# A change to a kernel

A Trainium2 kernel in Tile for eight cores. Each change is traced through the code before it is run; then its result is given, and at the end why.

## The inputs

From the reference program:

~~~python
D_MODEL = 1024
BATCH = 1
SEQ = 1024
DEPTH = 2
CHUNK = 64
N_A = max(1, DEPTH // 2)
N_B = DEPTH - N_A
GDN_HEADS = 8
GDN_HEAD_DIM = 128
GDN_WIDTH = GDN_HEADS * GDN_HEAD_DIM
CONV_WIDTH = 4
SB_HEADS = 16
SB_HEAD_DIM = 64
SB_WIDTH = SB_HEADS * SB_HEAD_DIM
Q_BLOCK = 128
EPS = 1e-6
kernel_name = "yoco_gdn_stickbreaking_trunk"
_drawn_inputs = setup_float32
def setup_float32(seed: int = 0) -> dict:
    key = jax.random.key(0)
    ks = jax.random.split(key, 24)
    D = D_MODEL
    nrm = lambda k, shape, s: jax.random.normal(k, shape, jnp.float32) * s
    dt = jnp.exp(jax.random.uniform(ks[8], (N_A, GDN_HEADS), minval=np.log(1e-3), maxval=np.log(1e-1)))
    return {
        "x": nrm(ks[0], (BATCH, SEQ, D), 1.0),
        "c": nrm(ks[1], (BATCH, D), 1.0),
        "norm_g": 1.0 + nrm(ks[2], (DEPTH, D), 0.02),
        "w_ada": nrm(ks[3], (DEPTH, D, 3 * D), 0.5 * D ** -0.5),
        "b_ada": nrm(ks[4], (DEPTH, 3 * D), 0.02),
        "w_in_a": nrm(ks[5], (N_A, D, 4 * GDN_WIDTH + 2 * GDN_HEADS), D ** -0.5),
        "conv_w_a": nrm(ks[6], (N_A, CONV_WIDTH, 3 * GDN_WIDTH), CONV_WIDTH ** -0.5),
        "a_log_a": jnp.log(jax.random.uniform(ks[7], (N_A, GDN_HEADS), minval=1.0, maxval=16.0)),
        "dt_bias_a": dt + jnp.log(-jnp.expm1(-dt)),
        "o_gain_a": 1.0 + nrm(ks[9], (N_A, GDN_HEAD_DIM), 0.02),
        "w_out_a": nrm(ks[10], (N_A, GDN_WIDTH, D), GDN_WIDTH ** -0.5),
        "kv_norm_g": 1.0 + nrm(ks[11], (D,), 0.02),
        "w_ada_kv": nrm(ks[12], (D, 2 * D), 0.5 * D ** -0.5),
        "b_ada_kv": nrm(ks[13], (2 * D,), 0.02),
        "w_kv": nrm(ks[14], (D, 2 * SB_WIDTH), D ** -0.5),
        "k_gain": 1.0 + nrm(ks[15], (SB_HEAD_DIM,), 0.02),
        "w_in_b": nrm(ks[16], (N_B, D, 2 * SB_WIDTH), D ** -0.5),
        "q_gain_b": 1.0 + nrm(ks[17], (N_B, SB_HEAD_DIM), 0.02),
        "w_out_b": nrm(ks[18], (N_B, SB_WIDTH, D), SB_WIDTH ** -0.5),
    }
def setup_float32(seed=0):
    import zlib
    import numpy as np
    out = dict(_drawn_inputs(seed))
    spreads = {}
    factors = {'norm_g': 7.725,
     'b_ada': 2.929,
     'o_gain_a': 8.0,
     'kv_norm_g': 8.0,
     'b_ada_kv': 8.0,
     'k_gain': 8.0,
     'q_gain_b': 8.0}
    for name, (base, spread) in spreads.items():
        noise = np.random.default_rng([zlib.crc32(name.encode()), seed]).standard_normal(out[name].shape)
        drawn = base * np.exp(spread * noise) if base else spread * noise
        out[name] = __import__('jax').numpy.asarray(drawn.astype(out[name].dtype))
    for name, factor in factors.items():
        out[name] = (out[name] * factor).astype(out[name].dtype)
    return out
def setup_inputs():
    return {k: jnp.asarray(v).astype(jnp.bfloat16) for k, v in setup_float32(0).items()}
~~~

## The kernel

This version passes the check below. Parts that the changes do not touch are left out, as marked.

~~~python
from concourse import mybir
import concourse.bass as bass
from concourse.libnrt import get_dma_mask_from_physical
from concourse.replica_groups import PhysicalAddress, logical_to_physical_core_id
ACT = mybir.ActivationFunctionType
OP = mybir.AluOpType
AX = mybir.AxisListType
ET_ = mybir.EngineType
BF = mybir.dt.bfloat16
HF = mybir.dt.float16
F32 = mybir.dt.float32
G8 = [list(range(8))]
AXES = ("core_a", "core_b", "hbm")
def input_shard_spec():
    return {
        "w_ada": (None, None, AXES),
        "w_ada_kv": (None, AXES),
        "a_log_a": (None, AXES),
        "dt_bias_a": (None, AXES),
    }
def kernel(tc, ins, outs):
    nc = tc.nc
    with tc.manual_schedule(engines={ET_.PE, ET_.SP, ET_.Pool, ET_.DVE, ET_.Activation}):
        body(tc, nc, ins, outs)
def phys_of(arm, rank):
    chip = arm.logical - arm.logical % 8
    return logical_to_physical_core_id(chip + rank, arm.node_id_4, trn_type="TRN2")
def to_root(arm, rank):
    return PhysicalAddress.from_phys(phys_of(arm, rank), node_id=arm.node_id_4)
def engines_of(arm, rank):
    return get_dma_mask_from_physical(int(arm) % 128, phys_of(arm, rank))
def arrivals(arm):
    here = phys_of(arm, 0)
    return sum(bin(get_dma_mask_from_physical(phys_of(arm, r), here)).count("1") for r in range(8))
def run_interleaved(main, fill, n=1):
    for _ in main:
        for _ in range(n):
            next(fill, None)
    for _ in fill:
        pass
def body(tc, nc, ins, outs):
    V, S, P, T, Y = nc.vector, nc.scalar, nc.gpsimd, nc.tensor, nc.sync
    out = outs[0]
    pools = {}
    def open_pool(name, **kw):
        cm = tc.sbuf_pool(name=name, **kw)
        pools[name] = cm
        return cm.__enter__()
    def close_pool(name):
        pools.pop(name).__exit__(None, None, None)
    sb = open_pool("sb", bufs=1)
    wk = open_pool("wk", bufs=2)
# ... lines 53 to 55 left out
    def bank(dt=F32, n=None):
        return pp.tile([128, n or (512 if dt == F32 else 1024)], dt, name="b", tag="b")
    def t_(shape, dt, name, tag=None, pool=None, at=None):
        if at is None:
            return (pool or sb).tile(shape, dt, name=name, tag=tag or name)
        return pa.tile(shape, dt, name=name, tag=tag or name, offset=at)
    def flat(ap):
        return ap.rearrange("p a b -> p (a b)")
    def after(ins_, dep, reason):
        tc.add_manual_dep(ins_.ins, dep.ins.name, mybir.DependencyInfo(mybir.DependencyClass.Sync, mybir.DependencyReason.DATA), reason=reason)
    O_X = 0
    O_H = O_X + 16384
    O_W = O_H + 16384
    O_A0 = O_W + 8256
    O_PRE = O_A0 + 6144
    O_ACT = O_PRE + 6336
    O_DG = O_ACT + 6144
    O_ET = O_DG + 3072
    O_M1 = O_ET + 4096
    O_STG = O_M1 + 10240
    O_G0 = O_STG + 6144
    O_TH = O_G0 + 2048
    x = ins["x"]
    def rows(ap):
        return ap.rearrange("(a b) -> a b", b=128)
    RC = t_([8, 128], BF, "RC", at=O_PRE + 4096)
    Y.dma_start(out=RC[:], in_=rows(ins["c"][0, :]))
# ... lines 83 to 92 left out
    def load_x(i):
        return Y.dma_start(out=xt[i][:], in_=x[0, 128 * i : 128 * i + 128, :])
    for i in range(4):
        load_x(i)
    zer = t_([128, 512], BF, "zer", at=O_PRE + 2048 * 3)
    V.memset(zer[:], 0.0)
    def warm(n, w=512, src=None):
        wb = bank()
        z = zer if src is None else src
        for _ in range(n):
            T.matmul(wb[:, 0:w], lhsT=z[:, 0:128], rhs=z[:, 0:w], start=True, stop=True)
# ... lines 104 to 109 left out
    P.affine_select(out=idn[:], in_=idn[:], pattern=[[-1, 128]], compare_op=OP.not_equal, fill=1.0, base=0, channel_multiplier=1)
# ... lines 111 to 116 left out
    U = t_([128, 128], BF, "U")
    P.affine_select(out=U[:], in_=ones[:], pattern=[[1, 128]], compare_op=OP.is_ge, fill=0.0, base=0, channel_multiplier=-1)
    NU = t_([128, 128], BF, "NU")
    P.tensor_scalar(NU[:], U[:], -1.0, None, OP.mult)
    SU = t_([128, 128], HF, "SU")
    P.affine_select(out=SU[:], in_=ones[:], pattern=[[1, 128]], compare_op=OP.is_ge, fill=0.0, base=-1, channel_multiplier=-1)
    z1 = wk.tile([128, 128], BF, name="dgt", tag="dgt", bufs=4)
    P.memset(z1[:], 0.0)
    mpos = t_([128, 128], BF, "mpos")
    P.affine_select(out=mpos[:], in_=z1[:], pattern=[[1, 128]], compare_op=OP.is_ge, fill=1e30, base=0, channel_multiplier=-1)
    mkeep = t_([128, 128], BF, "mkeep")
    P.affine_select(out=mkeep[:], in_=z1[:], pattern=[[-1, 128]], compare_op=OP.is_ge, fill=-1e9, base=-1, channel_multiplier=1)
    masks = {}
    def make_mask(b_):
        m = wk.tile([128, 64], HF, name="mw", tag="mw")
        n2 = 64 // b_
        P.memset(m[:], 1.0)
        mv = m[:].rearrange("p (g j) -> p g j", j=b_)
        P.affine_select(out=mv, in_=mv, pattern=[[-2 * b_, n2], [0, b_]], compare_op=OP.is_ge, fill=0.0, base=-b_, channel_multiplier=1)
        P.affine_select(out=mv, in_=mv, pattern=[[2 * b_, n2], [0, b_]], compare_op=OP.is_ge, fill=0.0, base=2 * b_ - 1, channel_multiplier=-1)
        m4 = t_([128, 256], HF, f"mm{b_}")
        P.tensor_copy(m4[:].rearrange("p (a b) -> p a b", a=4), m[:].unsqueeze(1).to_broadcast([128, 4, 64]))
        masks[b_] = m4
# ... lines 140 to 150 left out
    LV = (1, 2, 4, 8, 16, 32, 64)
# ... lines 152 to 157 left out
    dt32 = t_([128, 2], F32, "dt32")
    xs = [t_([128, 1024], HF, f"xs{i}", at=O_STG + 2048 * i if i < 3 else O_M1 + 2048 * (i - 3)) for i in range(8)]
    def rsqrt_(o, i_, scale):
        n = i_.shape[1]
        P.tensor_scalar(o, i_, scale, 1e-6, OP.mult, OP.add)
        P.tensor_tensor(o, o, mhalf[:, 0:n], OP.pow)
# ... lines 164 to 176 left out
    def behind(d, dep=None):
        after(d, trig0 if dep is None else dep, "behind a send")
    for i in range(4, 8):
        behind(load_x(i), rs_op)
# ... lines 181 to 183 left out
    RCW = t_([12, 128], BF, "RCW")
    cw = ins["conv_w_a"][0, :, :]
    for qi in (1, 0, 2):
        behind(Y.dma_start(out=RCW[4 * qi : 4 * qi + 4, :], in_=cw[:, bass.ds(pid * 128 + 1024 * qi, 128)]))
    dtf = t_([128, 2], BF, "sc2")
    behind(Y.dma_start(out=dtf[:, 0:1], in_=ins["a_log_a"][0:1, 0:1].to_broadcast([128, 1])))
# ... lines 190 to 200 left out
    rsx = mod0[:, :, 3]
    m0 = t_([128, 24], F32, "m0")
    sc0 = t_([128, 8], F32, "sc0")
    def scale_x(i, eng):
        if eng is S:
            S.activation(xs[i][:], xt[i][:], ACT.Copy, scale=mod0[:, i, 3:4])
            return
        eng.tensor_scalar(xs[i][:], xt[i][:], mod0[:, i, 3:4], None, OP.mult)
    for b_ in LV:
        make_mask(b_)
    scale_x(0, V)
    scale_x(1, S)
    scale_x(2, V)
    V.tensor_tensor(m0[:].rearrange("p (r j) -> p r j", j=3), mod0[:, :, 0:3], RT0[:, 0:24].rearrange("p (r j) -> p r j", j=3), OP.add)
    V.scalar_tensor_tensor(sc0[:], m0[:, 8:16], 1.0, RT0[:, 24:32], OP.add, OP.mult)
    scale_x(4, V)
    scale_x(3, S)
    hT = [[t_([128, 512], HF, f"hT{k}_{hh}", at=O_H + 8192 * hh + 1024 * k) for k in range(8)] for hh in range(2)]
    def trans_x(hh):
        bs = [bank(HF) for _ in range(4)]
        for i in range(4):
            for k in range(8):
                c0 = 512 * (k % 2) + 128 * i
                T.transpose(bs[k // 2][:, c0 : c0 + 128], xs[4 * hh + i][:, 128 * k : 128 * k + 128], idh[:])
            if hh == 0:
                warm(1)
        return bs
    def evac_x(hh, b, g, eng):
        for k in (2 * g, 2 * g + 1):
            src = b[:, 512 * (k % 2) : 512 * (k % 2) + 512]
            if eng is S:
                S.activation(hT[hh][k][:], src, ACT.Identity, scale=sc0[:, k : k + 1], bias=m0[:, k : k + 1])
            else:
                V.tensor_scalar(hT[hh][k][:], src, sc0[:, k : k + 1], m0[:, k : k + 1], OP.mult, OP.add)
    bx0 = trans_x(0)
    evac_x(0, bx0[0], 0, S)
# ... lines 237 to 245 left out
    RTC = t_([128, 12], F32, "RTC")
# ... lines 247 to 254 left out
    R = t_([64, 128], BF, "R")
# ... lines 256 to 268 left out
    dcv = [t_([128, 4, 128], HF, f"dcv{q}", at=O_DG + 1024 * q) for q in range(3)]
    def taps(q):
        for j in range(4):
            P.tensor_scalar(dcv[q][:, j, :], idn[:], RTC[:, 4 * q + j : 4 * q + j + 1], None, OP.mult)
    taps(1)
    gates = [t_([128, 1024], HF, "gate0", at=O_G0)]
    def gate_gen(gi, mm, eng):
        for hh in range(2):
            b = bank()
            for i in range(4):
                k = 4 * hh + i
                dgt = wk.tile([128, 128], HF, name="dgt", tag="dgt", bufs=4)
                eng.tensor_scalar(dgt[:], idn[:], mm[:, 16 + k : 17 + k], None, OP.mult)
                T.matmul(b[:, 128 * i : 128 * i + 128], lhsT=ones[:], rhs=dgt[:], start=True, stop=True)
            S.copy(gates[gi][:, 512 * hh : 512 * hh + 512], b[:])
            yield
    Xs, XTs = [], []
    for h in range(2):
        for nm, l in (("X", Xs), ("XT", XTs)):
            t = t_([128, 4, 128], HF, f"{nm}s{h}", at=O_X + 12288 + 2048 * (nm == "X") + 1024 * h)
            V.tensor_copy(t[:], idh[:].unsqueeze(1).to_broadcast([128, 4, 128]))
            l.append(t)
    pre = [[t_([128, 515], HF, f"pre{qi}_{hh}", at=O_PRE + 1056 * (3 * hh + qi)) for qi in range(3)] for hh in range(2)]
    act = [[t_([128, 512], HF, f"act{qi}_{hh}", at=O_ACT + 1024 * (3 * hh + qi)) for qi in range(3)] for hh in range(2)]
    for q in range(3):
        V.memset(pre[0][q][:, 0:3], 0.0)
    zs = t_([128, 8, 128], HF, "zs", at=O_A0 + 4096)
    zab = t_([128, 8, 2], F32, "zab")
    zbanks = {}
    def th_tile(n=512):
        return wk.tile([128, n], F32, name="th", tag="th")
    def zab_proj(hh):
        for i2 in range(2):
            b = bank()
            for i in range(2):
                c0 = 128 * (2 * i2 + i)
                for k in range(8):
                    T.matmul(b[:, 130 * i : 130 * i + 130], lhsT=hT[hh][k][:, c0 : c0 + 128], rhs=wz[:, k, :], start=(k == 0), stop=(k == 7))
            b3 = b[:, 0:260].rearrange("p (a c) -> p a c", c=130)
            t0 = 4 * hh + 2 * i2
            V.tensor_copy(zab[:, t0 : t0 + 2, :], b3[:, :, 128:130])
            zbanks[t0] = b3
    def zsilu(t0):
        b3 = zbanks.pop(t0)[:, :, 0:128]
        th = th_tile(256)
        t3 = th[:].rearrange("p (a c) -> p a c", a=2)
        S.activation(t3, b3, ACT.Tanh, scale=0.5)
        V.scalar_tensor_tensor(zs[:, t0 : t0 + 2, :], t3, 1.0, b3, OP.add, OP.mult)
    def proj(hh, qi, eng):
        b = bank()
        for k in range(8):
            T.matmul(b[:], lhsT=wq3[qi][:, k, :], rhs=hT[hh][k][:], start=(k == 0), stop=(k == 7))
            if k % 2 == 1:
                yield
        (S.copy if eng is S else V.tensor_copy)(pre[hh][qi][:, 3:515], b[:])
        if hh == 0:
            P.tensor_copy(pre[1][qi][:, 0:3], pre[0][qi][:, 512:515])
    def conv(hh, qi):
        b = bank()
        for j in range(4):
            T.matmul(b[:], lhsT=dcv[qi][:, j, :], rhs=pre[hh][qi][:, j : j + 512], start=(j == 0), stop=(j == 3))
            if j % 2 == 1:
                yield
        th = th_tile()
        S.activation(th[:], b[:], ACT.Tanh, scale=0.5)
        yield
        V.scalar_tensor_tensor(act[hh][qi][:], th[:], 1.0, b[:], OP.add, OP.mult)
    def run(g):
        for _ in g:
            pass
    beta = t_([128, 8], F32, "beta")
    ya = t_([128, 8], F32, "ya")
    zab_proj(0)
    zsilu(0)
    zsilu(2)
    run(proj(0, 1, S))
    gg = gate_gen(0, m0, P)
    zab_proj(1)
    S.activation(ya[:], zab[:, :, 1], ACT.Softplus, bias=dt32[:, 1:2])
    ghi = t_([128, 8], BF, "ghi")
    V.tensor_scalar(ghi[:], ya[:], ea[:, 0:1], None, OP.mult)
    glo = t_([128, 8], BF, "glo")
    V.scalar_tensor_tensor(glo[:], ya[:], ea[:, 0:1], ghi[:], OP.mult, OP.subtract)
    S.activation(beta[:], zab[:, :, 0], ACT.Tanh, scale=0.5)
    P.tensor_scalar(beta[:], beta[:], 0.5, 0.5, OP.mult, OP.add)
    k1 = proj(1, 1, V)
    run(k1)
    k0c = conv(0, 1)
    run(k0c)
    b = bank()
    T.matmul(b[:, 0:8], lhsT=U[:], rhs=ghi[:], start=True, stop=False)
    T.matmul(b[:, 0:8], lhsT=U[:], rhs=glo[:], start=False, stop=True)
    T.matmul(b[:, 8:16], lhsT=ones[:], rhs=ghi[:], start=True, stop=False)
    T.matmul(b[:, 8:16], lhsT=ones[:], rhs=glo[:], start=False, stop=True)
    eg2 = t_([128, 16], F32, "eg2")
    S.activation(eg2[:], b[:, 0:16], ACT.Exp, scale=-1.0)
    eg, egl = eg2[:, 0:8], eg2[:, 8:16]
    gc = t_([128, 8], F32, "gc")
    V.tensor_copy(gc[:], b[:, 0:8])
    kd0 = t_([128, 8], F32, "kd0")
    V.tensor_sub(kd0[:], gc[:], b[:, 8:16])
    S.activation(kd0[:], kd0[:], ACT.Exp)
    ET = [t_([128, 4, 128], HF, f"ET{h}", at=O_ET + 1024 * h) for h in range(2)]
    ETs = [t_([128, 4, 128], HF, f"ETs{h}", at=O_ET + 2048 + 1024 * h) for h in range(2)]
    def decay(h):
        b = bank()
        for i in range(4):
            n = 4 * h + i
            o = b[:, 128 * i : 128 * i + 128]
            hi, lo = ghi[:, n : n + 1].to_broadcast([128, 128]), glo[:, n : n + 1].to_broadcast([128, 128])
            T.matmul(o, lhsT=hi, rhs=U[:], start=True, stop=False)
            T.matmul(o, lhsT=lo, rhs=U[:], start=False, stop=False)
            T.matmul(o, lhsT=NU[:], rhs=hi, start=False, stop=False)
            T.matmul(o, lhsT=NU[:], rhs=lo, start=False, stop=False)
            T.matmul(o, lhsT=idn[:], rhs=mpos[:], start=False, stop=True)
        S.activation(flat(ET[h][:]), b[:], ACT.Exp, scale=-1.0)
        V.tensor_tensor(ETs[h][:], ET[h][:], SU[:].unsqueeze(1).to_broadcast([128, 4, 128]), OP.mult)
    decay(0)
    next(gg, None)
    next(gg, None)
    next(gg, None)
    taps(0)
    taps(2)
    k1c = conv(1, 1)
    run(k1c)
    ss = t_([128, 16], F32, "ss")
    nb2 = t_([128, 8], F32, "nb2")
    rk = t_([128, 8], F32, "rk")
    ik = t_([128, 8], F32, "ik")
    brk = t_([128, 8], F32, "brk")
    nbrk = t_([128, 8], F32, "nbrk")
    kd = t_([128, 8], F32, "kd")
    HT = {}
    for j, nm in enumerate(("NT", "ke", "kdec", "Qd", "attT", "dM")):
        HT[nm] = [t_([128, 4, 128], HF, f"{nm}{h}", at=O_X + 2048 * j + 1024 * h) for h in range(2)]
    HT["vb"] = [t_([128, 4, 128], HF, f"vb{h}", at=O_A0 + 1024 * h) for h in range(2)]
    for j, nm in enumerate(("u", "wn", "MT", "QT", "og")):
        HT[nm] = [t_([128, 4, 128], HF, f"{nm}{h}", at=O_H + 2048 * j + 1024 * h) for h in range(2)]
    Sb = [t_([128, 128], HF, f"Sb{n}", at=O_A0 + 2048 + 256 * n) for n in range(8)]
    ogT = t_([128, 8, 128], HF, "ogT", at=O_PRE)
    so = t_([128, 8], F32, "so")
    e2 = t_([128, 8], F32, "e2")
    fr = t_([128, 8], F32, "fr")
    RT = t_([128, 64], F32, "RT")
    def bc(ap, n=4):
        return ap.unsqueeze(2).to_broadcast([128, n, 128])
    def v4(b):
        return b[:, 0:512].rearrange("p (a b) -> p a b", a=4)
    def sumsq(h, qi, eng):
        a_ = act[h][qi]
        sq = wk.tile([128, 512], HF, name="sq", tag="sq")
        eng.tensor_tensor(sq[:], a_[:], a_[:], OP.mult)
        b = bank(n=8)
        for i in range(4):
            T.matmul(b[:, i : i + 1], lhsT=sq[:, 128 * i : 128 * i + 128], rhs=ones[:, 0:1], start=True, stop=True)
        o = 8 * (qi == 0) + 4 * h
        V.tensor_scalar(ss[:, o : o + 4], b[:, 0:4], 4e-6, None, OP.add)
    def gram(h):
        c4 = slice(4 * h, 4 * h + 4)
        ak = act[h][1]
        b = bank()
        for i in range(4):
            T.matmul(b[:, 128 * i : 128 * i + 128], lhsT=ak[:, 128 * i : 128 * i + 128], rhs=ak[:, 128 * i : 128 * i + 128], start=True, stop=True)
        sumsq(h, 1, V)
        V.reciprocal(nb2[:, c4], ss[:, c4])
        V.scalar_tensor_tensor(nb2[:, c4], nb2[:, c4], -1.0, beta[:, c4], OP.mult, OP.mult)
        for i in range(4):
            V.scalar_tensor_tensor(HT["NT"][h][:, i, :], b[:, 128 * i : 128 * i + 128], nb2[:, 4 * h + i : 4 * h + i + 1], ETs[h][:, i, :], OP.mult, OP.mult)
        P.tensor_tensor(rk[:, c4], ss[:, c4], mhalf[:, 0:4], OP.pow)
        P.tensor_tensor(ik[:, c4], ss[:, c4], rk[:, c4], OP.mult)
        P.tensor_scalar(ik[:, c4], ik[:, c4], 0.5, None, OP.mult)
        P.tensor_tensor(brk[:, c4], beta[:, c4], rk[:, c4], OP.mult)
        P.tensor_scalar(nbrk[:, c4], brk[:, c4], -1.0, None, OP.mult)
        P.tensor_tensor(kd[:, c4], kd0[:, c4], rk[:, c4], OP.mult)
    def trans4(a_):
        b = bank(HF, n=512)
        for i in range(4):
            T.transpose(b[:, 128 * i : 128 * i + 128], a_[:, 128 * i : 128 * i + 128], idh[:])
        return v4(b)
    def scale4(dst, src, sc, h):
        for i in range(4):
            S.activation(dst[:, i, :], src[:, i, :], ACT.Copy, scale=sc[:, 4 * h + i : 4 * h + i + 1])
    def prep_k(h):
        c4 = slice(4 * h, 4 * h + 4)
        bk = trans4(act[h][1])
        yield
        scale4(HT["ke"][h], bk, eg, h)
        V.tensor_tensor(HT["kdec"][h][:], bk, bc(kd[:, c4]), OP.mult)
        for i in range(4):
            P.tensor_scalar(HT["dM"][h][:, i, :], idh[:], egl[:, 4 * h + i : 4 * h + i + 1], None, OP.mult)
        yield
    def prep_v(h):
        c4 = slice(4 * h, 4 * h + 4)
        bv = trans4(act[h][2])
        yield
        V.tensor_tensor(HT["vb"][h][:], bv, bc(ik[:, c4]), OP.mult)
    def prep_q(h):
        c4 = slice(4 * h, 4 * h + 4)
        aq, ak, av = act[h]
        b = bank()
        for i in range(4):
            T.matmul(b[:, 128 * i : 128 * i + 128], lhsT=ak[:, 128 * i : 128 * i + 128], rhs=aq[:, 128 * i : 128 * i + 128], start=True, stop=True)
        yield
        for i in range(4):
            V.scalar_tensor_tensor(HT["attT"][h][:, i, :], b[:, 128 * i : 128 * i + 128], rk[:, 4 * h + i : 4 * h + i + 1], ET[h][:, i, :], OP.mult, OP.mult)
        bq = trans4(aq)
        yield
        scale4(HT["Qd"][h], bq, eg, h)
        yield
        sumsq(h, 0, V)
        V.tensor_scalar(e2[:, c4], ss[:, 8 + 4 * h : 12 + 4 * h], 4.0 * 128 * 1e-6, None, OP.mult)
    def cols(t, lb, par):
        return t.rearrange("p a (g h j) -> p (a g) h j", h=2, j=lb)[:, :, par, :]
    def cols1(t, lb, par):
        return t.rearrange("p (g h j) -> p g h j", h=2, j=lb)[:, :, par, :]
    def solve_level(h, l):
        lb = LV[l]
        NT, X, XT = HT["NT"][h], Xs[h], XTs[h]
        b = bank(n=256)
        for i in range(4):
            T.matmul(b[:, 64 * i : 64 * i + 64], lhsT=NT[:, i, :], rhs=cols1(X[:, i, :], lb, 0), start=True, stop=True)
        Yt = Ys[h]
        V.tensor_tensor(cols(Yt[:], lb, 0), b[:].rearrange("p (g j) -> p g j", j=lb), masks[lb][:].rearrange("p (g j) -> p g j", j=lb), OP.mult)
        yield
        b2 = bank(n=256)
        for i in range(4):
            T.matmul(b2[:, 64 * i : 64 * i + 64], lhsT=Yt[:, i, :], rhs=cols1(XT[:, i, :], lb, 1), start=True, stop=True)
        if lb < 64:
            b3 = bank(n=256)
            for i in range(4):
                o = b3[:, 64 * i : 64 * i + 64]
                T.matmul(o, lhsT=idh[:], rhs=cols1(X[:, i, :], lb, 0), start=True, stop=False)
                T.matmul(o, lhsT=XT[:, i, :], rhs=cols1(Yt[:, i, :], lb, 0), start=False, stop=True)
        xo_ = cols(XT[:], lb, 1)
        V.scalar_tensor_tensor(xo_, b2[:].rearrange("p (g j) -> p g j", j=lb), ev[:, l : l + 1], xo_, OP.mult, OP.add)
        if lb < 64:
            S.copy(cols(X[:], lb, 0), b3[:].rearrange("p (g j) -> p g j", j=lb))
        yield
    def post(h):
        c4 = slice(4 * h, 4 * h + 4)
        XT = XTs[h]
        ke, vb, kdec, Qd, attT, dM = (HT[n][h] for n in ("ke", "vb", "kdec", "Qd", "attT", "dM"))
        u, wn, MT, QT = (HT[n][h] for n in ("u", "wn", "MT", "QT"))
        b = bank()
        for i in range(4):
            T.matmul(b[:, 128 * i : 128 * i + 128], lhsT=XT[:, i, :], rhs=ke[:, i, :], start=True, stop=True)
        V.tensor_tensor(wn[:], v4(b), bc(nbrk[:, c4]), OP.mult)
        b = bank()
        for i in range(4):
            T.matmul(b[:, 128 * i : 128 * i + 128], lhsT=XT[:, i, :], rhs=vb[:, i, :], start=True, stop=True)
        scale4(u, v4(b), brk, h)
        yield
        b = bank()
        for i in range(4):
            o = b[:, 128 * i : 128 * i + 128]
            T.matmul(o, lhsT=idh[:], rhs=dM[:, i, :], start=True, stop=False)
            T.matmul(o, lhsT=wn[:, i, :], rhs=kdec[:, i, :], start=False, stop=True)
        V.tensor_copy(flat(MT[:]), b[:])
        b = bank()
        for i in range(4):
            o = b[:, 128 * i : 128 * i + 128]
            T.matmul(o, lhsT=Qd[:, i, :], rhs=idh[:], start=True, stop=False)
            T.matmul(o, lhsT=wn[:, i, :], rhs=attT[:, i, :], start=False, stop=True)
        S.copy(flat(QT[:]), b[:])
        yield
    obs = {}
    def out_block(n):
        h, i = n // 4, n % 4
        attT, u, QT = (HT[nm][h] for nm in ("attT", "u", "QT"))
        ob = bank(n=128)
        T.matmul(ob[:], lhsT=attT[:, i, :], rhs=u[:, i, :], start=True, stop=(n == 0))
        if n > 0:
            T.matmul(ob[:], lhsT=QT[:, i, :], rhs=Sb[n][:], start=False, stop=True)
        j = wk.tile([128, 128], BF, name="jo", tag="jo")
        S.activation(j[:], ob[:], ACT.Square, scale=(4.0 / 128) ** 0.5, accum_out=so[:, n : n + 1])
        obs[n] = ob
    def out_scale(n):
        c2 = slice(n - 1, n + 1)
        P.tensor_tensor(fr[:, c2], so[:, c2], e2[:, c2], OP.add)
        P.tensor_tensor(fr[:, c2], fr[:, c2], mhalf[:, 0:2], OP.pow)
    def out_gate(n):
        for m in (n - 1, n):
            V.scalar_tensor_tensor(HT["og"][m // 4][:, m % 4, :], obs.pop(m)[:], fr[:, m : m + 1], zs[:, m, :], OP.mult, OP.mult)
    def out_trans(n):
        tb = bank(HF, n=256)
        for j, m in enumerate((n - 1, n)):
            T.transpose(tb[:, 128 * j : 128 * j + 128], HT["og"][m // 4][:, m % 4, :], idh[:])
        S.activation(flat(ogT[:, n - 1 : n + 1, :]), tb[:], ACT.Copy, scale=RT[:, 58:59])
    def scan():
        for n in range(8):
            h, i = n // 4, n % 4
            kdec, u, MT = (HT[nm][h] for nm in ("kdec", "u", "MT"))
            if n < 7:
                b = bank(n=128)
                T.matmul(b[:], lhsT=kdec[:, i, :], rhs=u[:, i, :], start=True, stop=(n == 0))
                if n > 0:
                    T.matmul(b[:], lhsT=MT[:, i, :], rhs=Sb[n][:], start=False, stop=True)
                V.tensor_copy(Sb[n + 1][:], b[:])
            out_block(n)
            if n % 2 == 1:
                out_scale(n)
            if n >= 3 and n % 2 == 1:
                out_gate(n - 2)
            if n >= 4 and n % 2 == 0:
                out_trans(n - 3)
            yield
        out_gate(7)
        out_trans(5)
        out_trans(7)
    def params_T():
        rp1 = bank(BF)
        T.transpose(rp1[:, 0:64], R[:], idn[0:64, 0:64])
        V.tensor_copy(RT[:], rp1[:, 0:64])
        yield
    mp1 = []
    def mod1_gen():
        mp = bank()
        for w, n, o in ((wada1, 3, 0), (wadk, 2, 3)):
            for j in range(n):
                for k in range(8):
                    T.matmul(mp[:, o + j : o + j + 1], lhsT=w[:, k, 128 * j : 128 * j + 128], rhs=ca[:, k : k + 1], start=(k == 0), stop=(k == 7))
                yield
        mod1s = t_([128, 8], F32, "mod1s")
        P.memset(mod1s[:], 0.0)
        V.tensor_scalar(mod1s[:, 0:5], mp[:, 0:5], 0.5, None, OP.mult)
        mod1 = t_([128, 8, 8], F32, "mod1")
        with tc.collective(replica_groups=G8, shared_outs=[mod1[:]], sems=1) as cc:
            (r,) = cc.sems
            cc.remote_dma_broadcast_einops(mod1[:], mod1s[:], remote_sem=r, repeat="R p f -> S p R f")
            cc.wait_inc(r, 16, acquire=[mod1[:]])
        mp1.extend([mod1])
        yield
    def mod1_use():
        mod1 = mp1[0]
        m1 = t_([128, 24], F32, "m1")
        P.tensor_tensor(m1[:].rearrange("p (r j) -> p r j", j=3), mod1[:, :, 0:3], RT[:, 0:24].rearrange("p (r j) -> p r j", j=3), OP.add)
        mk = t_([128, 16], F32, "mk")
        P.tensor_tensor(mk[:].rearrange("p (r j) -> p r j", j=2), mod1[:, :, 3:5], RT[:, 24:40].rearrange("p (r j) -> p r j", j=2), OP.add)
        sc1 = t_([128, 8], F32, "sc1")
        P.tensor_scalar(sc1[:], m1[:, 8:16], 1.0, None, OP.add)
        P.tensor_tensor(sc1[:], sc1[:], RT[:, 40:48], OP.mult)
        sck = t_([128, 8], F32, "sck")
        P.tensor_scalar(sck[:], mk[:, 8:16], 1.0, None, OP.add)
        P.tensor_tensor(sck[:], sck[:], RT[:, 48:56], OP.mult)
        kqg = t_([128, 1], F32, "kqg")
        P.tensor_scalar(kqg[:], RT[:, 56:57], 0.125, None, OP.mult)
        P.tensor_tensor(kqg[:], kqg[:], RT[:, 57:58], OP.mult)
        return m1, mk, sc1, sck, kqg
    woap = t_([128, 8, 1024], HF, "woap")
    wkv = t_([128, 8, 2048], BF, "wkv")
    winb = t_([128, 8, 2048], BF, "winb")
    def bulk_loads():
        big = [(wkv, ins["w_kv"][:, :], j) for j in (0, 1)] + [(winb, ins["w_in_b"][0, :, :], j) for j in (0, 1)]
        big += [(wkv, ins["w_kv"][:, :], j) for j in (2, 3)] + [(winb, ins["w_in_b"][0, :, :], j) for j in (2, 3)]
        for k in range(8):
            wst = t_([128, 1024], BF, f"woa{k}", at=O_STG + 2048 * (k % 3))
            behind(Y.dma_start(out=wst[:], in_=ins["w_out_a"][0, 128 * k : 128 * k + 128, :]))
            (V if k % 3 == 2 else P).tensor_tensor(woap[:, k, :], wst[:], gates[0][:], OP.mult)
            if k >= 2:
                load_big(*big.pop(0))
            yield
        for w in big:
            load_big(*w)
    def load_big(w, src, j):
        for k in range(0, 8, 2):
            behind(Y.dma_start(out=w[:, k : k + 2, 512 * j : 512 * j + 512], in_=src.rearrange("(k p) c -> p k c", p=128)[:, k : k + 2, 512 * j : 512 * j + 512]))
    decay(1)
    gram(0)
    gram(1)
    def solver(h):
        for l in range(7):
            yield from solve_level(h, l)
    def fill_v():
        yield from proj(0, 2, S)
        yield from proj(1, 2, S)
        yield from conv(0, 2)
        yield from conv(1, 2)
        yield from prep_v(0)
        yield from prep_v(1)
        yield from params_T()
        yield from mod1_gen()
    def fill_q():
        yield from prep_k(0)
        yield from proj(0, 0, S)
        yield from prep_k(1)
        yield from proj(1, 0, S)
        yield from conv(0, 0)
        yield from conv(1, 0)
        yield from prep_q(0)
        yield from prep_q(1)
    def z_gen():
        zsilu(4)
        yield
        zsilu(6)
        yield
    def both(*gens):
        gens = list(gens)
        while gens:
            for g_ in list(gens):
                try:
                    next(g_)
                except StopIteration:
                    gens.remove(g_)
                    continue
                yield
    f = both(fill_v(), fill_q(), z_gen())
    sv = [solver(0), solver(1)]
    bl = bulk_loads()
    for st_ in range(14):
        for h in range(2):
            next(sv[h], None)
            next(f, None)
            if st_ % 2 == 1:
                next(f, None)
        if st_ % 2 == 0:
            next(bl, None)
    run(sv[0])
    run(sv[1])
    run(f)
    run(bl)
    wob = t_([128, 8, 128], BF, "wob")
    behind(Y.dma_start(out=wob[:], in_=ins["w_out_b"][0, :, :].rearrange("(k p) c -> p k c", p=128)[:, :, bass.ds(pid * 128, 128)]))
    wobp = t_([128, 8, 128], HF, "wobp")
    m1, mk, sc1, sck, kqg = mod1_use()
    gsel = t_([128, 1], F32, "gsel")
    Y.dma_start(out=gsel[:], in_=m1[:, bass.ds(pid + 16, 1)])
    def gate1_gen():
        for _ in range(4):
            yield
        dgt = wk.tile([128, 128], HF, name="dgt", tag="dgt", bufs=4)
        V.tensor_scalar(dgt[:], idn[:], gsel[:, 0:1], None, OP.mult)
        b = bank(n=128)
        T.matmul(b[:], lhsT=ones[:], rhs=dgt[:], start=True, stop=True)
        yield
        g1 = wk.tile([128, 128], HF, name="dgt", tag="dgt", bufs=4)
        S.copy(g1[:], b[:])
        yield
        V.tensor_tensor(wobp[:], wob[:], g1[:].unsqueeze(1).to_broadcast([128, 8, 128]), OP.mult)
    run(post(0))
    run(post(1))
    run_interleaved(scan(), gate1_gen())
    ogA = t_([128, 8, 128], HF, "ogA", at=O_PRE + 2048)
    def a2a(dst, src):
        with tc.collective(replica_groups=G8, shared_outs=[dst[:]], sems=1) as cc:
            (r,) = cc.sems
            cc.remote_dma_broadcast_einops(dst[:], src[:], remote_sem=r, rearrange="R p S f -> S p R f")
            cc.wait_inc(r, 16, acquire=[dst[:]])
        return cc.last_trigger
    a2a(ogA, ogT)
    eps = t_([128, 1], F32, "eps")
    V.memset(eps[:], 1e-6)
    hb2 = t_([128, 2], BF, "hb2")
    V.memset(hb2[:], 0.0)
    V.memset(hb2[0:64, 0:1], 1.0)
    V.memset(hb2[64:128, 1:2], 1.0)
    tiny = t_([128, 1], F32, "tiny")
    S.activation(tiny[:], eps[:], ACT.Sqrt)
    warm(6, src=xown)
    def rsqrt_act(o, i_, scale):
        S.activation(o, i_, ACT.Sqrt, scale=scale, bias=eps[:, 0:1])
        V.reciprocal(o, o)
    x1 = t_([128, 1024], F32, "x1")
    x1h = t_([128, 1024], HF, "xn", at=O_PRE + 4096)
    ss1 = t_([128, 2], F32, "ss1")
    yb = []
    for hh in range(2):
        sl = slice(512 * hh, 512 * hh + 512)
        b = bank()
        T.matmul(b[:], lhsT=idn[:], rhs=xown[:, sl], start=True, stop=False)
        for k in range(8):
            T.matmul(b[:], lhsT=ogA[:, k, :], rhs=woap[:, k, sl], start=False, stop=(k == 7))
        j = wk.tile([128, 512], BF, name="j5", tag="th")
        S.activation(j[:], b[:], ACT.Square, accum_out=ss1[:, hh : hh + 1])
        V.tensor_copy(x1h[:, sl], b[:])
        if hh == 0:
            S.copy(x1[:, sl], b[:])
        yb.append(b)
    rs1 = t_([128, 1], F32, "rs1")
    V.tensor_add(rs1[:], ss1[:, 0:1], ss1[:, 1:2])
    rsqrt_act(rs1[:], rs1[:], 1.0 / 1024)
    dg1 = t_([128, 128], HF, "dg1")
    V.tensor_scalar(dg1[:], idh[:], rs1[:, 0:1], None, OP.mult)
    warm(4, src=xown)
    xb = [bank(), bank()]
    for k in range(8):
        T.matmul(xb[k // 4][:, 128 * (k % 4) : 128 * (k % 4) + 128], lhsT=x1h[:, 128 * k : 128 * k + 128], rhs=dg1[:], start=True, stop=True)
    hk = [t_([128, 128], HF, f"hk{k}", tag=f"mm{LV[k]}" if k < 7 else "Y0") for k in range(8)]
    hq = [t_([128, 128], HF, f"hq{k}") for k in range(8)]
    def modulate(o, k, sc, sh, eng):
        src = xb[k // 4][:, 128 * (k % 4) : 128 * (k % 4) + 128]
        if eng is S:
            S.activation(o[:], src, ACT.Identity, scale=sc[:, k : k + 1], bias=sh[:, k : k + 1])
        else:
            V.tensor_scalar(o[:], src, sc[:, k : k + 1], sh[:, k : k + 1], OP.mult, OP.add)
    KO = (0, 4, 1, 5, 2, 6, 3, 7)
    for k in KO:
        modulate(hk[k], k, sck, mk, V if k < 4 else S)
    for k in KO:
        modulate(hq[k], k, sc1, m1, V if k < 4 else S)
    V.tensor_copy(x1[:, 512:1024], yb[1][:])
    close_pool("pa")
    pb = open_pool("pb", bufs=1, reuse_waits="tile")
    kTs, kTa, vs, va, zTs, zTa = (t_([128, 8, 128], HF, n, pool=pb) for n in ("kTs", "kTa", "vs", "va", "zTs", "zTa"))
    x1c = t_([128, 8, 128], F32, "x1c", pool=pb)
    qTs, qTa = (t_([128, 8, 130], HF, n, pool=pb) for n in ("qTs", "qTa"))
# ... lines 774 to 777 left out
    def send(j, dst, src):
        cc.remote_dma_broadcast_einops(dst[:], src[:], remote_sem=cc.sems[j], rearrange="R p S f -> S p R f")
        cc.wait_inc(cc.sems[j], 16, acquire=[dst[:]])
    def proj_t(h, w, c0, mid=None):
        b = bank()
        for k in KO:
            T.matmul(b[:], lhsT=h[k][:], rhs=w[:, k, c0 : c0 + 512], start=(k == KO[0]), stop=(k == KO[-1]))
            if k == KO[3] and mid is not None:
                mid()
        return b
    def proj_f(h, w, c0):
        b = bank()
        for i in range(4):
            for k in range(8):
                T.matmul(b[:, 128 * i : 128 * i + 128], lhsT=w[:, k, c0 + 128 * i : c0 + 128 * i + 128], rhs=h[k][:], start=(k == 0), stop=(k == 7))
        return b
    def norm_k(b, hh):
        b3 = b[:].rearrange("p (a d) -> p a d", d=64)
        s2 = pb.tile([128, 8, 64], F32, name="s2", tag="s2", bufs=2)
        S.activation(s2[:], b3, ACT.Square)
        rsh = wk.tile([128, 8], F32, name="rsh", tag="rsh")
        V.reduce_sum(rsh[:], s2[:], AX.X)
        rsqrt_act(rsh[:], rsh[:], 1.0 / 64)
        V.tensor_tensor(nk[hh][:].rearrange("p (a d) -> p a d", d=64), b3, rsh[:].unsqueeze(2).to_broadcast([128, 8, 64]), OP.mult)
    def trans_k(hh):
        tb = bank(HF, n=512)
        for i in range(4):
            T.transpose(tb[:, 128 * i : 128 * i + 128], nk[hh][:, 128 * i : 128 * i + 128], idh[:])
        S.activation(flat(kTs[:, 4 * hh : 4 * hh + 4, :]), tb[:], ACT.Copy, scale=kqg[:, 0:1])
    sqs = [pb.tile([128, 512], BF, name="sqq", tag="sqq", bufs=2) for _ in range(2)]
    rqb = bank(n=16)
    def square_q(b, hh):
        S.activation(sqs[hh][:], b[:], ACT.Square)
        V.tensor_copy(qTs[:, 4 * hh : 4 * hh + 4, 0:128], b[:].rearrange("p (a t) -> p a t", t=128))
    def sum_q(hh):
        for i in range(4):
            j = 4 * hh + i
            T.matmul(rqb[:, 2 * j : 2 * j + 2], lhsT=sqs[hh][:, 128 * i : 128 * i + 128], rhs=hb2[:], start=True, stop=True)
# ... lines 816 to 828 left out
    rq = wk.tile([128, 16], F32, name="rq", tag="rq")
# ... lines 830 to 839 left out
    def proj_z(hh):
        b = proj_f(hq, winb, 1024 + 512 * hh)
        sg = pb.tile([128, 512], F32, name="sg", tag="sg", bufs=2)
        S.activation(sg[:], b[:], ACT.Sigmoid)
        V.tensor_tensor(flat(zTs[:, 4 * hh : 4 * hh + 4, :]), b[:], sg[:], OP.mult)
# ... lines 845 to 850 left out
    def att_logits(i, h):
        n = 128 * (i + 1)
        hp = slice(64 * h, 64 * h + 64)
        keep = pb.tile([128, 1024], F32, name="keep", tag="keep", bufs=4)
        for c0 in range(0, n, 512):
            cw_ = min(512, n - c0)
            b = bank()
            last = c0 + cw_ == n
            T.matmul(b[:, 0:cw_], lhsT=qTa[hp, i, 0:128], rhs=kflat[hp, c0 : c0 + cw_], start=True, stop=not last)
            if last:
                T.matmul(b[:, cw_ - 128 : cw_], lhsT=idn[:], rhs=mkeep[:], start=False, stop=True)
            S.activation(keep[:, c0 : c0 + cw_], b[:, 0:cw_], ACT.Sigmoid, scale=rqn[:, i, h : h + 1])
        A = As[cnt[0] % 3]
# ... lines 864 to 866 left out
        w = pb.tile([128, 1024], HF, name="w", tag="w", bufs=3)
        P.tensor_tensor(w[:, 0:n], A[:, 1025 - n : 1025], A[:, 1024 - n : 1024], OP.subtract)
        return w
    def att_trans(i, h, w):
        n = 128 * (i + 1)
        tb = bank(HF)
        for s in range(i + 1):
            T.transpose(tb[:, 128 * s : 128 * s + 128], w[:, 128 * s : 128 * s + 128], idh[:])
        wT = pb.tile([128, 1024], HF, name="wT", tag="wT", bufs=3)
        S.copy(wT[:, 0:n], tb[:, 0:n])
        return wT
    oTs = {}
    def att_out(i, h, wT):
        hp = slice(64 * h, 64 * h + 64)
        if h == 0:
            oTs[i] = bank(n=128)
        oT = oTs[i]
        for s in range(i + 1):
            T.matmul(oT[hp, :], lhsT=va[:, s, hp], rhs=wT[:, 128 * s : 128 * s + 128], start=(s == 0), stop=(s == i))
    def att_gate(i):
        j, a = where[i]
        V.tensor_tensor(os_[j][:, a, :], oTs.pop(i)[:], zTa[:, i, :], OP.mult)
    order = (0, 2, 7, 6, 5, 4, 3, 1)
    pieces = (order[0:3], order[3:5], order[5:7], order[7:8])
    np_ = len(pieces)
    od = [pb.tile([128, 8, 128 * len(p)], HF, name=f"oall{j}", tag=f"oall{j}") for j, p in enumerate(pieces)]
    xd = [t_([128, len(p), 8, 128], BF, f"xall{j}", tag=("wkv", "winb", "woap", "xown")[j]) for j, p in enumerate(pieces)]
    os_ = [pb.tile([128, len(p), 128], HF, name=f"o2{j}", tag=f"o2{j}") for j, p in enumerate(pieces)]
    xs_ = [pb.tile([128, len(p), 128], BF, name=f"xo{j}", tag=f"xo{j}") for j, p in enumerate(pieces)]
# ... lines 896 to 898 left out
    def gather(j):
        cc = ccr[0]
        cc.remote_dma_broadcast_einops(od[j][:], os_[j][:].rearrange("p a t -> p (a t)"), remote_sem=cc.sems[j], repeat="R p f -> S p R f")
        cc.wait_inc(cc.sems[j], 16, acquire=[od[j][:]])
    def columns(j):
        p = pieces[j]
        for a0 in range(0, len(p), 4):
# ... lines 906 to 912 left out
            a = 0
            while a < len(q):
                n = 1
                while a + n < len(q) and q[a + n] == q[a] - n:
                    n += 1
                V.tensor_tensor(xs_[j][:, a0 + a : a0 + a + n, :], b3[:, a : a + n, :], x1c[:, q[a] - n + 1 : q[a] + 1, :][:, ::-1, :], OP.add)
                a += n
    def to_rank0(js):
        cc = ccr[0]
        for arm in tc.SwitchCoreId([ET_.Pool], n=512):
            me = arm.logical % 8
            root = to_root(arm, 0)
            for j in js:
                for a in range(len(pieces[j])):
                    cc.remote_dma(xd[j][:, a, me, :], xs_[j][:, a, :], remote_sem=cc.sems[np_ + j], pid=root.pnc, routing_id=root.rid, dma_engine_mask=engines_of(arm, 0))
            if me == 0:
                for j in js:
                    cc.wait_inc(cc.sems[np_ + j], len(pieces[j]) * arrivals(arm), acquire=[xd[j][:]])
    units = [(i, h) for i in order for h in range(2)]
    ws, wts = {}, {}
    for step in range(len(units) + 4):
# ... lines 934 to 942 left out
        if 0 <= step - 3 < len(units):
            wts[step - 3] = att_trans(*units[step - 3], ws.pop(step - 3))
        if 0 <= step - 4 < len(units):
            att_out(*units[step - 4], wts.pop(step - 4))
        if step in (9, 10):
            att_gate(order[step - 9])
        if step >= 9 and step % 2 == 1:
            att_gate(units[step - 4][0])
        if step == 10:
# ... lines 952 to 973 left out
~~~

## The check

Each version is built for the chip and then run in the instruction-level simulator with its race detector on. The run must end, and the outputs must be finite and agree with the reference within bounds. A version can fail by a data race, a semaphore race, a deadlock, NaN or inf, wrong values, a read of memory that it has not written, or a refusal by the build. The simulator fills memory that was never written with NaN and refuses most reads of bytes that still belong to an earlier tile. Tile gives a tile its slot at its first write; tiles of one tag take their slots in the order in which the code first writes them, while other ready work may be reordered; a deadlock over slots is found when the kernel is built.

## Change 1, to the kernel above

~~~diff
--- before.py
+++ after.py
@@ -342,7 +342,7 @@
     zsilu(0)
     zsilu(2)
     run(proj(0, 1, S))
-    gg = gate_gen(0, m0, P)
+    gg = gate_gen(0, m0, V)
     zab_proj(1)
     S.activation(ya[:], zab[:, :, 1], ACT.Softplus, bias=dt32[:, 1:2])
     ghi = t_([128, 8], BF, "ghi")
@@ -384,13 +384,20 @@
         S.activation(flat(ET[h][:]), b[:], ACT.Exp, scale=-1.0)
         V.tensor_tensor(ETs[h][:], ET[h][:], SU[:].unsqueeze(1).to_broadcast([128, 4, 128]), OP.mult)
     decay(0)
+    taps(2)
+    taps(0)
+    fv_ = [proj(hh, q, S) for q in (2, 0) for hh in range(2)]
+    def fill_proj(n):
+        for _ in range(n):
+            while fv_ and next(fv_[0], StopIteration) is StopIteration:
+                fv_.pop(0)
+            if not fv_:
+                return
+    next(gg, None)
+    run(conv(1, 1))
     next(gg, None)
     next(gg, None)
-    next(gg, None)
-    taps(0)
-    taps(2)
-    k1c = conv(1, 1)
-    run(k1c)
+    fill_proj(2)
     ss = t_([128, 16], F32, "ss")
     nb2 = t_([128, 8], F32, "nb2")
     rk = t_([128, 8], F32, "rk")
@@ -414,22 +421,28 @@
         return ap.unsqueeze(2).to_broadcast([128, n, 128])
     def v4(b):
         return b[:, 0:512].rearrange("p (a b) -> p a b", a=4)
-    def sumsq(h, qi, eng):
+    def square(h, qi):
         a_ = act[h][qi]
         sq = wk.tile([128, 512], HF, name="sq", tag="sq")
-        eng.tensor_tensor(sq[:], a_[:], a_[:], OP.mult)
+        V.tensor_tensor(sq[:], a_[:], a_[:], OP.mult)
+        return sq
+    def sum_sq(h, qi, sq):
         b = bank(n=8)
         for i in range(4):
             T.matmul(b[:, i : i + 1], lhsT=sq[:, 128 * i : 128 * i + 128], rhs=ones[:, 0:1], start=True, stop=True)
         o = 8 * (qi == 0) + 4 * h
         V.tensor_scalar(ss[:, o : o + 4], b[:, 0:4], 4e-6, None, OP.add)
-    def gram(h):
+    gb = {}
+    def gram_mm(h):
+        ak = act[h][1]
+        b = gb[h] = bank()
+        for i in range(4):
+            T.matmul(b[:, 128 * i : 128 * i + 128], lhsT=ak[:, 128 * i : 128 * i + 128], rhs=ak[:, 128 * i : 128 * i + 128], start=True, stop=True)
+        return square(h, 1)
+    def gram(h, sq):
         c4 = slice(4 * h, 4 * h + 4)
-        ak = act[h][1]
-        b = bank()
-        for i in range(4):
-            T.matmul(b[:, 128 * i : 128 * i + 128], lhsT=ak[:, 128 * i : 128 * i + 128], rhs=ak[:, 128 * i : 128 * i + 128], start=True, stop=True)
-        sumsq(h, 1, V)
+        b = gb.pop(h)
+        sum_sq(h, 1, sq)
         V.reciprocal(nb2[:, c4], ss[:, c4])
         V.scalar_tensor_tensor(nb2[:, c4], nb2[:, c4], -1.0, beta[:, c4], OP.mult, OP.mult)
         for i in range(4):
@@ -453,7 +466,7 @@
         bk = trans4(act[h][1])
         yield
         scale4(HT["ke"][h], bk, eg, h)
-        V.tensor_tensor(HT["kdec"][h][:], bk, bc(kd[:, c4]), OP.mult)
+        scale4(HT["kdec"][h], bk, kd, h)
         for i in range(4):
             P.tensor_scalar(HT["dM"][h][:, i, :], idh[:], egl[:, 4 * h + i : 4 * h + i + 1], None, OP.mult)
         yield
@@ -461,7 +474,7 @@
         c4 = slice(4 * h, 4 * h + 4)
         bv = trans4(act[h][2])
         yield
-        V.tensor_tensor(HT["vb"][h][:], bv, bc(ik[:, c4]), OP.mult)
+        scale4(HT["vb"][h], bv, ik, h)
     def prep_q(h):
         c4 = slice(4 * h, 4 * h + 4)
         aq, ak, av = act[h]
@@ -475,7 +488,11 @@
         yield
         scale4(HT["Qd"][h], bq, eg, h)
         yield
-        sumsq(h, 0, V)
+    def sum_q_sq(h):
+        c4 = slice(4 * h, 4 * h + 4)
+        sq = square(h, 0)
+        yield
+        sum_sq(h, 0, sq)
         V.tensor_scalar(e2[:, c4], ss[:, 8 + 4 * h : 12 + 4 * h], 4.0 * 128 * 1e-6, None, OP.mult)
     def cols(t, lb, par):
         return t.rearrange("p a (g h j) -> p (a g) h j", h=2, j=lb)[:, :, par, :]
@@ -623,7 +640,7 @@
         for k in range(8):
             wst = t_([128, 1024], BF, f"woa{k}", at=O_STG + 2048 * (k % 3))
             behind(Y.dma_start(out=wst[:], in_=ins["w_out_a"][0, 128 * k : 128 * k + 128, :]))
-            (V if k % 3 == 2 else P).tensor_tensor(woap[:, k, :], wst[:], gates[0][:], OP.mult)
+            P.tensor_tensor(woap[:, k, :], wst[:], gates[0][:], OP.mult)
             if k >= 2:
                 load_big(*big.pop(0))
             yield
@@ -632,15 +649,18 @@
     def load_big(w, src, j):
         for k in range(0, 8, 2):
             behind(Y.dma_start(out=w[:, k : k + 2, 512 * j : 512 * j + 512], in_=src.rearrange("(k p) c -> p k c", p=128)[:, k : k + 2, 512 * j : 512 * j + 512]))
+    sq0 = gram_mm(0)
     decay(1)
-    gram(0)
-    gram(1)
+    fill_proj(2)
+    sq1 = gram_mm(1)
+    gram(0, sq0)
+    fill_proj(3)
+    gram(1, sq1)
+    fill_proj(4)
     def solver(h):
         for l in range(7):
             yield from solve_level(h, l)
     def fill_v():
-        yield from proj(0, 2, S)
-        yield from proj(1, 2, S)
         yield from conv(0, 2)
         yield from conv(1, 2)
         yield from prep_v(0)
@@ -649,9 +669,7 @@
         yield from mod1_gen()
     def fill_q():
         yield from prep_k(0)
-        yield from proj(0, 0, S)
         yield from prep_k(1)
-        yield from proj(1, 0, S)
         yield from conv(0, 0)
         yield from conv(1, 0)
         yield from prep_q(0)
@@ -671,7 +689,14 @@
                     gens.remove(g_)
                     continue
                 yield
-    f = both(fill_v(), fill_q(), z_gen())
+    def rest_proj():
+        while fv_:
+            fill_proj(1)
+            yield
+    def chain(*gens):
+        for g_ in gens:
+            yield from g_
+    f = chain(rest_proj(), both(fill_v(), fill_q(), z_gen()))
     sv = [solver(0), solver(1)]
     bl = bulk_loads()
     for st_ in range(14):
@@ -704,9 +729,11 @@
         S.copy(g1[:], b[:])
         yield
         V.tensor_tensor(wobp[:], wob[:], g1[:].unsqueeze(1).to_broadcast([128, 8, 128]), OP.mult)
-    run(post(0))
-    run(post(1))
-    run_interleaved(scan(), gate1_gen())
+    run_interleaved(post(0), both(sum_q_sq(0), sum_q_sq(1)))
+    sc_ = scan()
+    for _ in post(1):
+        next(sc_)
+    run_interleaved(sc_, gate1_gen())
     ogA = t_([128, 8, 128], HF, "ogA", at=O_PRE + 2048)
     def a2a(dst, src):
         with tc.collective(replica_groups=G8, shared_outs=[dst[:]], sems=1) as cc:
~~~

### Trace

1. Diff hunks in order.
 - `gate_gen(0, m0, V)`: the `dgt` writes (tag `dgt`, 4 slots) move from Pool to Vector.
 - After `decay(0)`: `taps(2)` and `taps(0)` come earlier. `fv_` holds four `proj` generators, stepped by `fill_proj`. `conv(1, 1)` sits between gate trips.
 - `sumsq` splits into `square` (tag `sq`, 2 slots) and `sum_sq` (one bank). `gram` splits into `gram_mm` and `gram`, with a bank kept in `gb`.
 - `prep_k` and `prep_v` write `kdec` and `vb` by `scale4` on Scalar.
 - The q sum of squares leaves `prep_q` for `sum_q_sq`.
 - `woap` is multiplied on Pool for every k.
 - The projections leave `fill_v` and `fill_q`; `rest_proj` and `chain` are added.
 - The tail interleaves `post(0)` with `sum_q_sq`, and `post(1)` with two trips of `scan`.

2. Gate on Vector. `eng.tensor_scalar(dgt[:], idn[:], mm[:, 16 + k : 17 + k], None, OP.mult)` reads SBUF and a [128,1] fp32 scalar, which Vector accepts. Each trip writes four tiles and emits four matmuls. The second trip reuses slots whose readers were emitted in the first. Trips one and two fill both 512-column halves of `gates[0]`; the third `next` ends the generator. The Pool product in `bulk_loads` comes later and takes a Tile dependency on both copies.

3. `taps`. `dcv[1]` was written by the earlier `taps(1)`; `conv(1, 1)` uses only `dcv[1]`. `taps(2)` and `taps(0)` write before any use of `dcv[2]` or `dcv[0]`, all in `fill_v` and `fill_q`. `RTC` is declared before `taps(1)`; its writers are left out, but `taps(1)` already reads it earlier in the code.

4. Does `fill_proj` lose or repeat a trip? `proj` yields None at k=1,3,5,7, and the fifth `next` does the copy and returns `StopIteration`. The loop then pops and steps the next generator.
 - `fill_proj(2)`: (0,2) reaches k=3. The next 2 take it to k=7, not yet copied.
 - `fill_proj(3)`: (0,2) is copied; (1,2) reaches k=5.
 - `fill_proj(4)`: (1,2) finishes k=7 and is copied; (0,0) reaches k=5.
 - `rest_proj`: first trip gives (0,0) k=7; the second copies it and gives (1,0) k=1; trips 3 to 5 reach k=7; the sixth copies, pops and finds the list empty.
 All 16 yields are used and four copies made.

5. Are `pre` columns 0:3 ready for the second half? `P.tensor_copy(pre[1][qi][:, 0:3], pre[0][qi][:, 512:515])` is emitted with the hh=0 copy, and `chain` starts the convolutions only after `rest_proj`. So `pre[1][2]` and `pre[1][0]` are complete in code order before `conv` reads them.

6. PSUM slots: can a bank's first write wait for a release emitted later on the same queue? The pool's count is in left-out lines; PSUM has 8 banks by the Trainium skill's PSUM page. Live banks in code order: `zbanks` 4 and 6 stay live (2). At `gram_mm(0)`: plus (0,2) plus `gb[0]` = 4. `decay(1)` makes 5, then gives one up after its Exp. `gram_mm(1)` makes 5 again. `sum_sq(0)` makes 6 and is read at once. After `gram(0)` one `gb` is gone. At the first solver trips: two z banks, one projection, `b2` and `b3` = 5. In `both`: two z banks, one `fill_v` bank, one `fill_q` bank, and two solver banks = 6. `z_gen` then frees its two in its first two rounds. The peak is 6.

7. Does the old code already hold z banks across more than eight allocations? Before its `zsilu(4)` it opens `proj`, `conv`, `b`, `decay`, two gate banks, `conv`, `decay` and four gram banks, which is 12. So slots are not given in strict rotation, and the live count of step 6 is the right measure.

8. Are partial sums safe while other groups run? Each `proj` owns its bank and sets `start=(k == 0)`; the PSUM page says `first_mm` clears bits only in the bank it writes. The interleaved gram, decay and solver groups write other banks, so no partial sum loses its bits.

9. Tag `sq`, 2 slots. `sq0` and `sq1` are both live until `gram(0)` and `gram(1)` read them. `sum_q_sq(0)` and `sum_q_sq(1)` also hold two, and neither asks for a third before a matmul reads the first. Tag `th`, 2 slots: `zsilu` writes and reads within one step; `fill_v` reaches its first Tanh in round 3, after both z rounds, and closes the second conv in round 7 before `fill_q`'s first Tanh. At most one is open across a yield.

10. `gram` values. `ETs[0]` comes from `decay(0)`, `ETs[1]` from `decay(1)`, emitted before `gram(1, sq1)`. `b = gb.pop(h)` takes the right bank. `act[1][1]` was finished by `run(conv(1, 1))`. All reads have writers of the same names.

11. `scale4(HT["kdec"][h], bk, kd, h)`: Scalar reads PSUM fp16, writes SBUF fp16, with `kd[:, 4h+i]` as scale; i=0..3 covers exactly `c4`. The product is the same. `kd` and `ik` are written on Pool in `gram`. Scalar may read PSUM and take a [128,1] scale, and `ke` already uses this form on the same bank.

12. Pool for `woap`: `wst`, `gates[0]` and `woap` are all SBUF. The staging slots `O_STG + 2048 * (k % 3)` recycle behind the product for k-3, emitted three trips before. Every wait points backwards.

13. Late reading of `act[h][0]`: is O_ACT overwritten before `square(h, 0)`? Printed later tiles at offsets are `ogT` (O_PRE), `ogA` (O_PRE+2048), `x1h` (O_PRE+4096) and the O_H, O_A0, O_X, O_ET and O_STG groups. O_PRE+6144 ends below O_ACT = O_PRE+6336. No printed tile lands there. `pa` closes much later.

14. `post` writes `u`, `wn`, `MT`, `QT` over `hT`. `run(f)` has emitted all `proj` reads before, so these tiles wait only on earlier reads.

15. `e2`: `post(0)` yields twice and starts both generators; the trailing loop in `run_interleaved` finishes them. So `e2[:, 0:8]` is written before `out_scale(1)`.

16. `scan` inside `post(1)`: two `next` calls run n=0 and n=1, which read h=0 tiles from the completed `post(0)`. n=4, the first to read h=1, runs after `post(1)` has returned. `Sb[1]` is written in n=0 before n=1. Live banks in this stretch: `obs[0]`, a state bank, at most two of `post`. At n=3 `obs` holds four before `out_gate(1)` drops two. The remaining six trips run with `gate1_gen`, as `sc_` resumes where it stopped.

17. Weighing. No fault is found on the printed lines. The riskiest new access is the projection bank held open across gram and solver work; step 6's peak of six, with `rest_proj` draining before `z_gen`, closes it. The forecast is a pass, with some doubt left for the unseen pool lines.

Verdict before the run: it passes the check (chance of passing: 87 in 100).

### Result

The version passed the check.

## Why change 1 passed

A near version read memory that it had not written, or went out of bounds:

~~~text
concourse.bass_interp.WorkerFailure: Worker process crashed during simulation: 1 (exit code 1), 3 (exit code 1), 4 (exit code 1), 5 (exit code 1), 6 (exit code 1), 7 (exit code 1)
Worker 1 raised RuntimeError: Attempt to read data for sbuf tensor e2_740 (id: 177) accessed memory that's uninitialized
(The other workers' errors are in this exception's `raised`, and on stderr.)
~~~

From that version to this one:

~~~diff
--- before.py
+++ after.py
@@ -730,11 +730,8 @@
         yield
         V.tensor_tensor(wobp[:], wob[:], g1[:].unsqueeze(1).to_broadcast([128, 8, 128]), OP.mult)
-    run(post(0))
+    run_interleaved(post(0), both(sum_q_sq(0), sum_q_sq(1)))
     sc_ = scan()
-    sq_ = both(sum_q_sq(0), sum_q_sq(1))
     for _ in post(1):
         next(sc_)
-        next(sq_, None)
-    run(sq_)
     run_interleaved(sc_, gate1_gen())
     ogA = t_([128, 8, 128], HF, "ogA", at=O_PRE + 2048)
~~~

The place that could most easily break is `e2`. The change takes `sumsq` out of `prep_q`, so `e2` is written only by the tail of `sum_q_sq`, after its one `yield`. Its first reader is `out_scale(1)`: `P.tensor_tensor(fr[:, c2], so[:, c2], e2[:, c2], OP.add)`.

Here `run_interleaved(post(0), both(sum_q_sq(0), sum_q_sq(1)))` keeps it right. The two yields of `post(0)` run the two `square` calls, and the trailing `for _ in fill` emits both `sum_sq` calls and both writes of `e2`, before `scan` starts.

In the near version, `for _ in post(1)` has two trips. Trip 1 ran block 0, then `square(0, 0)`. Trip 2 ran block 1 with `out_scale(1)`, then `square(1, 0)`. Both writes of `e2` came only in `run(sq_)`, after the read had been emitted. That fits the message, "sbuf tensor e2_740 ... accessed memory that's uninitialized"; the reading instruction is not named, but `out_scale(1)` is the only printed read of `e2` emitted before `run(sq_)`.

The rule comes from the code and the message: a dependency runs from an earlier-emitted write, so a read emitted before its first write gets nothing.

The trace in hindsight. The forecast was right. Step 15 decided it: `post(0)` yields twice and the trailing loop finishes both generators, so `e2[:, 0:8]` precedes `out_scale(1)`. The last step nevertheless ranked the projection bank as the riskiest access, while the near version broke on `e2`.

Step 13 is false in "No printed tile lands there": `zer` at `O_PRE + 2048 * 3` is 1024 bytes, reaching O_PRE+7168, past O_ACT = O_PRE+6336. It is an earlier tile, so the conclusion about later overwriting stands.

Steps 6 and 7 rest on the left-out PSUM pool lines and on a guess about slot assignment. The recounts of steps 4 and 9 hold. Step 7's 12 stops at `gram(1)`: two first-stage solver banks, a `proj` bank, a `prep_k` bank, `b2` and `b3` also come before the old `zsilu(4)`, which makes 18, so its answer of more than eight stands. Step 16 leaves `obs[1]` out of its live banks, although the second trip opens it; its other counts hold. The pass settles the slot doubt for this build; it says nothing about a chip.

To carry over. When a change moves a value's only write into a generator stepped beside its consumer, count the yields of both and check that the write is emitted before the consumer's first read.
